# Vector builds its one-hot matrices straight from the PSUM slot bank: bank plan, `slot_rows` and the `one_hot` operands

A Trainium2 kernel in raw Bass, reviewed for correctness before it was run.

## The reference

~~~python
import math
import jax, jax.numpy as jnp
from jax import lax
import numpy as np
D_MODEL = 2048
BATCH = 1
SEQ = 256
DEPTH = 1
SB_HEADS = 8
SB_HEAD_DIM = 128
SB_WIDTH = SB_HEADS * SB_HEAD_DIM
MLA_HEADS = 8
MLA_NOPE_DIM = 128
MLA_ROPE_DIM = 64
MLA_V_DIM = 128
MLA_Q_RANK = 512
MLA_KV_RANK = 256
MLA_WIDTH = MLA_HEADS * MLA_V_DIM
MLA_QK_DIM = MLA_NOPE_DIM + MLA_ROPE_DIM
MIX_WIDTH = SB_WIDTH + MLA_WIDTH
ROPE_THETA = 10000.0
Q_BLOCK = 128
IN_PROJ_WIDTH = 3 * SB_WIDTH + MLA_Q_RANK + MLA_KV_RANK + MLA_ROPE_DIM
IN_SPLITS = [SB_WIDTH, 2 * SB_WIDTH, 3 * SB_WIDTH, 3 * SB_WIDTH + MLA_Q_RANK,
             3 * SB_WIDTH + MLA_Q_RANK + MLA_KV_RANK]
PEER_HEADS = 8
PEER_N_KEYS = 128
PEER_N_EXPERTS = PEER_N_KEYS * PEER_N_KEYS
PEER_QUERY_DIM = 256
PEER_HALF = PEER_QUERY_DIM // 2
PEER_TOPK = 16
PEER_CHUNK = 128
NORM_EPS = 1e-6
kernel_name = "hymba_sba_mla_peer_adaln_block"
def rmsnorm(x, g):
    xf = x.astype(jnp.float32)
    y = xf * lax.rsqrt(jnp.mean(xf * xf, axis=-1, keepdims=True) + NORM_EPS)
    return (y * g.astype(jnp.float32)).astype(x.dtype)
def rope_tables(positions, dtype):
    inv_freq = ROPE_THETA ** (-jnp.arange(0, MLA_ROPE_DIM, 2, dtype=jnp.float32) / MLA_ROPE_DIM)
    ang = positions.astype(jnp.float32)[..., None] * inv_freq
    return jnp.cos(ang).astype(dtype), jnp.sin(ang).astype(dtype)
def apply_rope(x, cos, sin):
    half = x.shape[-1] // 2
    x1, x2 = x[..., :half], x[..., half:]
    return jnp.concatenate([x1 * cos - x2 * sin, x2 * cos + x1 * sin], axis=-1)
def stick_breaking_attention(q, k, v):
    seq = q.shape[1]
    scale = SB_HEAD_DIM ** -0.5
    outs = []
    for blk in range(seq // Q_BLOCK):
        start = blk * Q_BLOCK
        end = start + Q_BLOCK
        z = jnp.einsum('bqhd,bkhd->bhqk', q[:, start:end], k[:, :end]).astype(jnp.float32) * scale
        t_idx = start + jnp.arange(Q_BLOCK)[:, None]
        s_idx = jnp.arange(end)[None, :]
        mask = s_idx < t_idx
        log_one_minus = jnp.where(mask, jax.nn.log_sigmoid(-z), 0.0)
        between = lax.cumsum(log_one_minus, axis=3, reverse=True) - log_one_minus
        weights = jnp.where(mask, jnp.exp(jax.nn.log_sigmoid(z) + between), 0.0)
        outs.append(jnp.einsum('bhqk,bkhd->bqhd', weights.astype(v.dtype), v[:, :end]))
    return jnp.concatenate(outs, axis=1)
def mla_attention(q_nope, q_pe, k_nope, k_pe, v):
    seq = q_nope.shape[1]
    scale = MLA_QK_DIM ** -0.5
    outs = []
    for blk in range(seq // Q_BLOCK):
        start = blk * Q_BLOCK
        end = start + Q_BLOCK
        s = (jnp.einsum('bqhd,bkhd->bhqk', q_nope[:, start:end], k_nope[:, :end])
             + jnp.einsum('bqhr,bkr->bhqk', q_pe[:, start:end], k_pe[:, :end]))
        s = s.astype(jnp.float32) * scale
        t_idx = start + jnp.arange(Q_BLOCK)[:, None]
        s_idx = jnp.arange(end)[None, :]
        s = jnp.where(s_idx <= t_idx, s, -jnp.inf)
        p = jax.nn.softmax(s, axis=-1)
        outs.append(jnp.einsum('bhqk,bkhd->bqhd', p.astype(v.dtype), v[:, :end]))
    return jnp.concatenate(outs, axis=1)
def peer_ffn(h, w_q, keys1, keys2, u_tab, v_tab):
    b, s, d = h.shape
    q = jnp.einsum('bsd,dq->bsq', h, w_q).reshape(b, s, PEER_HEADS, 2, PEER_HALF)
    s1 = jnp.einsum('bshq,hnq->bshn', q[..., 0, :], keys1)
    s2 = jnp.einsum('bshq,hnq->bshn', q[..., 1, :], keys2)
    v1, i1 = lax.top_k(s1, PEER_TOPK)
    v2, i2 = lax.top_k(s2, PEER_TOPK)
    cand = (v1[..., :, None] + v2[..., None, :]).reshape(b, s, PEER_HEADS, PEER_TOPK * PEER_TOPK)
    cand_idx = (i1[..., :, None] * PEER_N_KEYS + i2[..., None, :]).reshape(b, s, PEER_HEADS, PEER_TOPK * PEER_TOPK)
    best, pos = lax.top_k(cand, PEER_TOPK)
    expert_idx = jnp.take_along_axis(cand_idx, pos, axis=-1)
    gates = jax.nn.softmax(best.astype(jnp.float32), axis=-1).astype(h.dtype)
    n_blk = (b * s) // PEER_CHUNK
    hc = h.reshape(n_blk, PEER_CHUNK, d)
    ic = expert_idx.reshape(n_blk, PEER_CHUNK, PEER_HEADS, PEER_TOPK)
    gc = gates.reshape(n_blk, PEER_CHUNK, PEER_HEADS, PEER_TOPK)
    def block_fn(args):
        hx, ix, gx = args
        u = jnp.take(u_tab, ix, axis=0)
        act = jax.nn.gelu(jnp.einsum('chkd,cd->chk', u, hx), approximate=False)
        vv = jnp.take(v_tab, ix, axis=0)
        return jnp.einsum('chk,chkd->cd', gx * act, vv)
    y = lax.map(block_fn, (hc, ic, gc))
    return y.reshape(b, s, d)
def setup_inputs(seed: int = 0) -> dict:
    key = jax.random.key(seed)
    ks = jax.random.split(key, 24)
    f32 = jnp.float32
    D = D_MODEL
    def nrm(k, shape, scale):
        return jax.random.normal(k, shape, f32) * scale
    def gain(k, shape):
        return 1.0 + 0.02 * jax.random.normal(k, shape, f32)
    offset = jax.random.randint(ks[2], (BATCH, 1), 0, 1024, dtype=jnp.int32)
    positions = (offset + jnp.arange(SEQ, dtype=jnp.int32)[None, :]).astype(jnp.int32)
    return {
        "x": nrm(ks[0], (BATCH, SEQ, D), 1.0),
        "c": nrm(ks[1], (BATCH, D), 1.0),
        "positions": positions,
        "w_ada": nrm(ks[3], (DEPTH, D, 6 * D), D ** -0.5),
        "b_ada": nrm(ks[4], (DEPTH, 6 * D), 0.02),
        "norm1_g": gain(ks[5], (DEPTH, D)),
        "w_in": nrm(ks[6], (DEPTH, D, IN_PROJ_WIDTH), D ** -0.5),
        "mla_q_norm_g": gain(ks[7], (DEPTH, MLA_Q_RANK)),
        "w_uq": nrm(ks[8], (DEPTH, MLA_Q_RANK, MLA_HEADS * MLA_QK_DIM), MLA_Q_RANK ** -0.5),
        "mla_kv_norm_g": gain(ks[9], (DEPTH, MLA_KV_RANK)),
        "w_ukv": nrm(ks[10], (DEPTH, MLA_KV_RANK, MLA_HEADS * (MLA_NOPE_DIM + MLA_V_DIM)), MLA_KV_RANK ** -0.5),
        "out_norm_sba_g": gain(ks[11], (DEPTH, SB_WIDTH)),
        "out_norm_mla_g": gain(ks[12], (DEPTH, MLA_WIDTH)),
        "w_o": nrm(ks[13], (DEPTH, MIX_WIDTH, D), MIX_WIDTH ** -0.5),
        "norm2_g": gain(ks[14], (DEPTH, D)),
        "w_peer_q": nrm(ks[15], (DEPTH, D, PEER_HEADS * PEER_QUERY_DIM), D ** -0.5),
        "peer_keys1": nrm(ks[16], (DEPTH, PEER_HEADS, PEER_N_KEYS, PEER_HALF), PEER_HALF ** -0.5),
        "peer_keys2": nrm(ks[17], (DEPTH, PEER_HEADS, PEER_N_KEYS, PEER_HALF), PEER_HALF ** -0.5),
        "peer_u": nrm(ks[18], (DEPTH, PEER_N_EXPERTS, D), D ** -0.5),
        "peer_v": nrm(ks[19], (DEPTH, PEER_N_EXPERTS, D), PEER_HEADS ** -0.5),
        "final_norm_g": gain(ks[20], (D,)),
    }
def reference(x, c, positions, w_ada, b_ada, norm1_g, w_in, mla_q_norm_g, w_uq, mla_kv_norm_g, w_ukv,
              out_norm_sba_g, out_norm_mla_g, w_o, norm2_g, w_peer_q, peer_keys1, peer_keys2,
              peer_u, peer_v, final_norm_g):
    b, s, d = x.shape
    cos, sin = rope_tables(positions, x.dtype)
    c_act = jax.nn.silu(c)
    for l in range(DEPTH):
        mod = (c_act @ w_ada[l] + b_ada[l])[:, None, :]
        sh1, sc1, g1, sh2, sc2, g2 = jnp.split(mod, 6, axis=-1)
        h = rmsnorm(x, norm1_g[l]) * (1.0 + sc1) + sh1
        proj = h @ w_in[l]
        sq, sk, sv, cq, ckv, kr = jnp.split(proj, IN_SPLITS, axis=-1)
        sb_out = stick_breaking_attention(
            sq.reshape(b, s, SB_HEADS, SB_HEAD_DIM),
            sk.reshape(b, s, SB_HEADS, SB_HEAD_DIM),
            sv.reshape(b, s, SB_HEADS, SB_HEAD_DIM)).reshape(b, s, SB_WIDTH)
        q = (rmsnorm(cq, mla_q_norm_g[l]) @ w_uq[l]).reshape(b, s, MLA_HEADS, MLA_QK_DIM)
        q_nope = q[..., :MLA_NOPE_DIM]
        q_pe = apply_rope(q[..., MLA_NOPE_DIM:], cos[:, :, None, :], sin[:, :, None, :])
        kv = (rmsnorm(ckv, mla_kv_norm_g[l]) @ w_ukv[l]).reshape(b, s, MLA_HEADS, MLA_NOPE_DIM + MLA_V_DIM)
        k_nope = kv[..., :MLA_NOPE_DIM]
        v_mla = kv[..., MLA_NOPE_DIM:]
        k_pe = apply_rope(kr, cos, sin)
        mla_out = mla_attention(q_nope, q_pe, k_nope, k_pe, v_mla).reshape(b, s, MLA_WIDTH)
        mixed = jnp.concatenate([rmsnorm(sb_out, out_norm_sba_g[l]),
                                 rmsnorm(mla_out, out_norm_mla_g[l])], axis=-1) @ w_o[l]
        x = x + g1 * mixed
        h2 = rmsnorm(x, norm2_g[l]) * (1.0 + sc2) + sh2
        x = x + g2 * peer_ffn(h2, w_peer_q[l], peer_keys1[l], peer_keys2[l], peer_u[l], peer_v[l])
    return rmsnorm(x, final_norm_g)
_drawn_inputs = setup_inputs
def setup_inputs(seed=0):
    import zlib
    import numpy as np
    out = dict(_drawn_inputs(seed))
    spreads = {}
    factors = {'norm1_g': 3.943,
     'mla_q_norm_g': 8.0,
     'mla_kv_norm_g': 4.349,
     'out_norm_sba_g': 14.246,
     'out_norm_mla_g': 14.623,
     'norm2_g': 10.403,
     'final_norm_g': 8.47}
    for name, (base, spread) in spreads.items():
        noise = np.random.default_rng([zlib.crc32(name.encode()), seed]).standard_normal(out[name].shape)
        drawn = base * np.exp(spread * noise) if base else spread * noise
        out[name] = __import__('jax').numpy.asarray(drawn.astype(out[name].dtype))
    for name, factor in factors.items():
        out[name] = (out[name] * factor).astype(out[name].dtype)
    return out
~~~

## The kernel before

This version passed the check below.

Parts that the change does not touch are left out, as marked.

~~~python
import math
from contextlib import ExitStack
import numpy as np
import concourse.bass as bass
from concourse import mybir
ALU = mybir.AluOpType
ACT = mybir.ActivationFunctionType
AX = mybir.AxisListType
F32 = mybir.dt.float32
F32R = mybir.dt.float32r
I32 = mybir.dt.int32
U32 = mybir.dt.uint32
P = 128
D = 2048
KC = D // P
T = 256
TT = T // P
H = 8
QR, KVR, ROPE, HALF = 512, 256, 64, 32
NK = 128
TOPK = 16
SB_SCALE = 128 ** -0.5
MLA_SCALE = 192 ** -0.5
EPS = 1e-6
NEG = -1e30
NTILES = NK
SLOTS = TT * H * TOPK
QJOBS = TT * H
QUAD = 32
QUADS = P // QUAD
GROUPS = TOPK // QUADS
KB = 1024
HALF_SLOTS = SLOTS // TT
HALF_GROUPS = HALF_SLOTS // QUADS
ALL_GROUPS = SLOTS // QUADS
DENSE = 40
SPARSE = NK - DENSE
PIECE = 4
QUARTER = DENSE // PIECE
BATCH = 8
BATCHES = P // BATCH
def build(nc, x, c, positions, w_ada, b_ada, norm1_g, w_in, mla_q_norm_g, w_uq, mla_kv_norm_g,
# ... lines 43 to 45 left out
    nc_sem = lambda name: ctx.enter_context(nc.semaphore(name))
    BASE = 16512
    A, B, C, E = BASE, BASE + 128 * KB, BASE + 172 * KB, BASE + 196 * KB
# ... lines 49 to 60 left out
    x2 = at("x2", A + 96 * KB, [P, TT, D])
    s_all = at("s_all", B, [P, TT, 2 * H, NK])
    hT = at("hT", B, [P, KC, T])
    hT_low = at("hT_low", B, [P, KC, T], F32R)
# ... lines 65 to 93 left out
    za = [at(f"za{k}", C + 4608 * k, [P, 3, 384]) for k in range(2)]
    ma = [at(f"ma{k}", C + 9216 + 3072 * k, [P, 2, 384]) for k in range(2)]
    sq = at("sq", C + 9216 + 6144, [P, 2, T])
    xs2 = at("xs2", C, [P, TT, D])
    g1b = at("g1b", C + 16 * KB, [P, D])
    knat = at("knat", B, [P, 2, H, P])
    ring_low = [at(f"ring_low{s}", A + 32 * KB * s, [P, 32 * KB // 4], F32R) for s in range(2)]
    mix_high_part = at("mix_high_part", C, [P, 2 * H, T], F32R)
    mix_low_part = at("mix_low_part", A + 112 * KB, [P, 2 * H, T], F32R)
    wo_high = [at(f"wo_high{b}", B + (8 + 4 * b) * KB, [P, 1024], F32R) for b in range(4)]
    tmpo = at("tmpo", B + 40 * KB, [P, 2, 512])
    junk2 = at("junk2", B + 24 * KB, [P, 512])
    kT = at("kT", B + 32 * KB, [P, 2 * H, P])
    pq = at("pq", B + 40 * KB, [P, 2, 2, T])
    h2 = at("h2", C, [P, TT, D])
    g2b = at("g2b", C, [P, D])
    fgb = [at(f"fgb{b}", o, [P, D // 2]) for b, o in enumerate((B + 4 * KB, B + 40 * KB))]
    v_rows = [at(f"v_rows{b}", A + (16 + 8 * b) * KB, [P, D]) for b in range(6)]
    u_rows = [at(f"u_rows{b}", A + (64 + 8 * b) * KB, [P, D]) for b in range(4)]
    dense_rows = [at(f"dense_rows{b}", o, [P, D]) for b, o in enumerate(
        (A, A + 8 * KB, B + 16 * KB, B + 24 * KB, C + 16 * KB))]
    spare_rows = dense_rows[:2] + [at(f"spare_rows{b}", A + (112 + 8 * b) * KB, [P, D]) for b in range(2)]
    tail_rows = dense_rows[2:] + [at("tail_rows", B + 32 * KB, [P, D])]
    dense_weight = [at("dense_weight0", B + 16 * KB, [P, 28, T]), at("dense_weight1", C + 16 * KB, [P, 8, T]), at("dense_weight2", B + 12 * KB, [P, 4, T])]
    WEIGHT_TILES = 0, 28, 36, 40
    low_hot = [at(f"low_hot{b}", B + 4 * b * KB, [P, BATCH, NK]) for b in range(2)]
    high_hot = [at(f"high_hot{b}", B + 8 * KB + 1280 * b, [P, BATCH, DENSE]) for b in range(2)]
    slot_rows = at("slot_rows", B + 8 * KB + 2560, [P, 3, P])
    dense_sums = at("dense_sums", B, [P, TT, 512])
    scaled = [at(f"scaled{t}", o, [P, D]) for t, o in enumerate((A + 112 * KB, B + 8 * KB))]
    ident = small("ident", [P, P])
    ones = small("ones", [P, P])
    iota16 = small("iota16", [P, TOPK])
    vcA = small("vcA", [P, P])
    vcB = small("vcB", [P, 54])
    modc = small("modc", [P, 96])
    cact = small("cact", [P, KC])
    a1c = small("a1c", [P, KC])
    a2c = small("a2c", [P, KC])
    posi = small("posi", [P, TT], I32)
    st = small("st", [P, 16])
    mxd = small("mxd", [P, 2, 8])
    rs_g = small("rs_g", [P, 2 * TT])
    expert = small("expert", [P, TT * H, TOPK], U32)
    gate = small("gate", [P, QJOBS, TOPK])
    gate_sum = small("gate_sum", [P, TT * H])
    hidden = small("hidden", [P, 4, TOPK])
    hidden_half = small("hidden_half", [P, 4, TOPK])
    kept = small("kept", [P, 2, TOPK])
    sparse = small("sparse", [P, TOPK], U32)
    halves = small("halves", [P, TT, 2, H, TOPK])
    iota128 = small("iota128", [P, NK])
    rt = at("rt", e_next[0], [P, 2, H * HALF])
    ident32 = small("ident32", [P, QUAD])
    expert_rows = small("expert_rows", [P, QJOBS, GROUPS, QUADS], U32)
# ... lines 149 to 156 left out
    ps = nc.alloc_psum_tensor("ps", [P, 8, 512], F32)
    cand = ps[:, 4, :].rearrange("p (k n) -> p k n", k=2)
    oh = ps[:, 5, :].rearrange("p (s r) -> p s r", r=TOPK)
    rest = ps[:, 5, 0:NK]
    filled = [nc_sem(f"bank{b}_filled") for b in range(8)]
    emptied = [nc_sem(f"bank{b}_emptied") for b in range(8)]
    unit, used = {}, [0] * 8
    def plan(names, banks):
        for k, name in enumerate(names):
            b = banks[k % len(banks)]
# ... lines 167 to 219 left out
    KH = KC // 2
    EARLY = 2 * KC
    ada_late_loaded = [nc_sem(f"ada_late{b}_loaded") for b in range(3)]
    ada_last_loaded = [nc_sem(f"ada_last{b}_loaded") for b in range(3)]
    LAST_PIECES = 6 * KC - 3
# ... lines 225 to 265 left out
    IN_ITEMS = [("cq", 3 * n_in, 512), ("ckv", 3 * n_in + QR, KVR + ROPE),
                ("q0", 0, 512), ("q1", 512, 512), ("k0", n_in, 512), ("k1", n_in + 512, 512),
                ("v0", 2 * n_in, 512), ("v1", 2 * n_in + 512, 512)]
    OPENING = ("cq", "ckv", "q0")
# ... lines 270 to 281 left out
    PAIRS = KC // 2
    def halves_read(high_read, n, last):
        return (high_read, PAIRS * n + PAIRS // 2 + 1), unit_read(last)
    const_ready, vec_loaded, x_loaded, pos_loaded = map(nc_sem, ("const_ready", "vec_loaded", "x_loaded", "pos_loaded"))
    silu_exp, row_var, row_std, row_rstd, xs_scaled, trig_arg, trig_ready = map(
        nc_sem, ("silu_exp", "row_var", "row_std", "row_rstd", "xs_scaled", "trig_arg", "trig_ready"))
    plan(["vecA", "vecB"], [0, 1])
    plan([f"xT{u}" for u in range(8)], [2, 3, 4, 5, 0, 1])
    plan([f"{name}_{i}" for name, _, _ in IN_ITEMS for i in range(2)], [0, 1, 2, 3, 4, 5])
    plan(["cqT0", "cqT1", "ckvT", "kpeT"] + [f"uq{u}" for u in range(4)] + ["qpe0", "qpe1"]
         + [f"kn{u}" for u in range(4)] + [f"vm{u}" for u in range(4)] + ["qpeT0", "qpeT1"], [4, 5, 0, 1, 2, 3])
    for n, (name, _, _) in enumerate(IN_ITEMS[3:]):
        plan_load(name, n % 2, halves_read(in_high_read, n, f"{name}_1"))
    plan_load("w_uq", 1, (unit_read("qpe1"),) * 2, pieces=(1, 0))
    plan_load("w_ukv", 0, (unit_read("vm3"),) * 2, pieces=(1, 0))
    attention_order = []
    for k in range(2 * H + 4):
        attention_order += [f"{kind}{k - lag}" for kind, lag in (("z", 0), ("o", 4), ("r", 2)) if 0 <= k - lag < 2 * H]
    plan(attention_order, [0, 1, 2, 3, 4, 5])
    plan(["w0_0_0", "w0_0_1"], [0, 1])
    plan([f"gb{g}" for g in range(4)], [2, 3, 4, 5])
    plan([f"w{n}_{g}_{t}" for n in range(4) for g in range(2) for t in range(TT) if n or g]
         + [f"kT{u}" for u in range(4)] + [f"h2T{u}" for u in range(8)], [2, 3, 4, 5, 0, 1])
    before_retrieval = list(used)
    plan([f"p{u}" for u in range(8)], [0, 1])
    plan([f"sc{u}" for u in range(8)], [2, 3])
    plan([f"h2_{u}" for u in range(8)], [6])
    plan([f"S{i}" for i in range(DENSE)] , [6, 7])
    plan([f"g2b{g}" for g in range(4)] + [f"fg{g}" for g in range(4)], [4, 5])
    for t in range(TT):
        plan([f"slots{t}"], [6])
        plan([f"dw{t}_{b}" for b in range(BATCHES)], [7, 6])
    for n in range(4):
        plan_load(f"w_o{n}", n % 2, halves_read(w_high_read, n, f"w{n}_1_1"))
    for n in range(4):
        plan_load(f"w_pq{n}", n % 2, ((q_half_read, n + 1), unit_read(f"p{2 * n + 1}")))
    x_view = x[0].rearrange("(t p) d -> p t d", p=P)
    VA = [(norm1_g, 0, 16), (norm2_g, 16, 16), (b_ada, 32, 96)]
    VB = [(c, 0, 16), (mla_q_norm_g, 16, 4), (mla_kv_norm_g, 20, 2), (out_norm_sba_g, 22, 8), (out_norm_mla_g, 30, 8), (final_norm_g.unsqueeze(0), 38, 16)]
    inv_freq = (np.float32(10000.0) ** (-np.arange(0, ROPE, 2, dtype=np.float32) / np.float32(ROPE))).astype(np.float32)
    lat_norm, lat_normed, kpad_blank, kpad_ready, qpe_ready = map(
        nc_sem, ("lat_norm", "lat_normed", "kpad_blank", "kpad_ready", "qpe_ready"))
    h_moved_vec, h_moved_act, h_high, h_low, a1_ready, cact_ready = map(
        nc_sem, ("h_moved_by_vector", "h_moved_by_scalar", "h_high", "h_low", "a1_ready", "cact_ready"))
    wuq_view = w_uq[0].rearrange("(kc p) n -> p kc n", p=P)
    wukv_view = w_ukv[0].rearrange("(kc p) n -> p kc n", p=P)
    wo_view = w_o[0].rearrange("(kc p) n -> p kc n", p=P)
    wpq_view = w_peer_q[0].rearrange("(kc p) n -> p kc n", p=P)
    def group(eng, name, width, kc):
        return loaded(eng, name)[:, 0:kc * width].rearrange("p (kc n) -> p kc n", kc=kc)
    class Pair:
        def __init__(self, name, c, m, high, width=512):
            self.c, self.name, self.m, self.width = c, name, m, width
            self.slot = item[name][0]
            self.depth = len(high)
            self.high = self.chunks(high[self.c % self.depth][:, :])
            self.whole = self.chunks(ring[self.slot][:, 1024 * m:1024 * m + 1024])
            self.low = self.chunks(ring_low[self.slot][:, 1024 * m:1024 * m + 1024])
        def chunks(self, columns):
            return columns.rearrange("p (k n) -> p k n", k=2)[:, :, 0:self.width]
        def of(self, part, k, lo=0, n=None):
            return part[:, k, lo:self.width if n is None else lo + n]
        def make_high(self, act, made, read):
            if self.m % (PAIRS // 2) == 0:
                loaded(act, self.name, self.m // (PAIRS // 2))
            if self.c >= self.depth:
                act.wait_ge(read, self.c - self.depth + 1)
            nc.scalar.copy(self.high, self.whole).then_inc(made, 1)
        def make_low(self, dve, high_made, done):
            dve.wait_ge(high_made, self.c + 1)
# ... lines 352 to 394 left out
    WIDTH = {name: width for name, _, width in IN_ITEMS}
    COL = {name: col for name, col, _ in IN_ITEMS}
    ADA_IN, ADA_OUT = 71, 86
    ada_after = {c: (37 + (c - 4) * 11 // 18, 37 + (c - 3) * 11 // 18) for c in range(4, 22)}
    ada_after.update({c: (48 + (c - 25) * 11 // 15, 48 + (c - 24) * 11 // 15) for c in range(25, 40)})
    JOBS = 2 * H
# ... lines 401 to 404 left out
    SCALED, DECAY, WEIGHT = 0, 1, 2
    PROB, PROBT = 0, 1
# ... lines 407 to 414 left out
    def h2_evict(eng, u):
        bank = full(eng, f"h2T{u}")
        for k in range(2):
            ch = 2 * u + k
            if eng is nc.scalar:
                ins = nc.scalar.activation(h2T[:, ch, :], bank[:, T * k:T * k + T], ACT.Identity,
                                           bias=modc[:, SH2 + ch:SH2 + ch + 1], scale=a2c[:, ch:ch + 1])
            else:
                ins = nc.vector.tensor_scalar(h2T[:, ch, :], bank[:, T * k:T * k + T], a2c[:, ch:ch + 1],
# ... lines 424 to 432 left out
    experts_ready, experts_spread, shifted, exponents, gates_ready, dots, activated, weighted, weights_spread, diagonal, summed, ident32_ready, halves_joined = map(
        nc_sem, ("experts_ready", "experts_spread", "shifted", "exponents", "gates_ready", "dots", "activated", "weighted",
                 "weights_spread", "diagonal", "summed", "ident32_ready", "halves_joined"))
    one_hots, row_hots, dense_used, dense_summed, dense_taken, dense_added = map(
        nc_sem, ("one_hots", "row_hots", "dense_used", "dense_summed", "dense_taken", "dense_added"))
    y_taken, y_added, y_squared, y_var, y_std, y_rstd, y_done, out_stored = map(
        nc_sem, ("y_taken", "y_added", "y_squared", "y_var", "y_std", "y_rstd", "y_done", "out_stored"))
    LAST = SLOTS - len(u_rows)
    HALVED = 6
    LEAD, LAG = 31, 20
    HOT_KEY, HOT_END = 107, 168
    LEAD_GROUPS, LAG_GROUPS = (HOT_KEY - LEAD) // QUADS, (HOT_END - LAG) // QUADS
    TAIL = SLOTS - TOPK
    TAIL_FREE = 254
    REOPENED = 140
    SPARE = [(76, 124), (76, 124), (76, 116), (76, TAIL), (REOPENED, TAIL)]
    G2_KEY = 146
    AHEAD = 5, 9, 6
# ... lines 451 to 515 left out
    def dense_rows_used(eng, s):
        if s < DENSE:
            full(eng, f"S{s}")
        else:
            eng.wait_ge(dense_used, s - DENSE + 1)
    def dense_arrived(s):
        rows, landed, use = dense_place(s)
        nc.tensor.wait_ge(landed, 16 * (use + 1))
        return rows
    with nc.Block() as block:
# ... lines 526 to 593 left out
        def _(pool):
# ... lines 595 to 636 left out
            last_sparse = pool.to_reg(NK * SPARSE - 1)
            def gather(places, buf, done, table):
                nc.gpsimd.indirect_dma_start(buf[:, :], None, table, bass.IndirectOffsetOnAxis(ap=places, axis=0),
                                             bounds_check=last_sparse, oob_is_err=False).then_inc(done, 16)
# ... lines 641 to 651 left out
            def gather_v(n):
# ... lines 653 to 662 left out
                elif TAIL <= n < TAIL + 6:
                    pool.wait_ge(dense_used, DENSE)
                elif row_home[n][0] == len(v_rows) + 2 and row_before[n] is not None and row_before[n] < REOPENED <= n:
                    pool.wait_ge(y_added, 4)
# ... lines 667 to 680 left out
        def _(pe):
# ... lines 682 to 1004 left out
            def scattered(i):
                t, b = divmod(i, BATCHES)
                bank = take(pe, f"dw{t}_{b}")
                pe.wait_ge(one_hots, i + 1)
                pe.wait_ge(row_hots, i + 1)
                for k in range(BATCH):
# ... lines 1011 to 1049 left out
        def _(act):
# ... lines 1051 to 1109 left out
            for j in range(4):
# ... lines 1111 to 1115 left out
                for half, moved in enumerate((h_moved_vec, h_moved_act)):
                    act.wait_ge(moved, j + 1)
                    c = slice(4 * j + 2 * half, 4 * j + 2 * half + 2)
                    nc.scalar.copy(hT_high[:, c, :], hT[:, c, :]).then_inc(h_high, 1)
            evicted = {1: [("cq", 0), ("cq", 1)], 3: [("ckv", 0), ("ckv", 1)], 4: [("q0", 0)], 5: [("q0", 1)]}
            for n, (name, _, _) in enumerate(IN_ITEMS[3:-1]):
# ... lines 1122 to 1158 left out
            def first(j):
                h, k = j // 2, (j // 2) % 2
                if j % 2 == 0:
# ... lines 1162 to 1164 left out
                    act_steps.wait(act)
                    nc.scalar.activation(w, w, ACT.Ln, bias=1.0).then_inc(log_term, 1)
                else:
                    act.wait_ge(row_max, h + 1)
# ... lines 1169 to 1193 left out
            def gate_rows_out():
                for g in range(4):
                    b = full(act, f"gb{g}")
                    empty(nc.scalar.copy(g1b[:, 512 * g:512 * g + 512], b), f"gb{g}")
            def group_std():
                act.wait_ge(grp_norm, 1)
# ... lines 1200 to 1212 left out
            for n in range(4):
                for m in range(PAIRS):
                    if n == 0:
                        copied(act, f"o{4 * m + 2 if 2 * m < H else 4 * m + 3 - 2 * H}")
                        if m == PAIRS - 1:
                            act.wait_ge(squares_summed, JOBS)
                        nc.scalar.copy(mix_high_part[:, 2 * m:2 * m + 2, :], mix[:, 2 * m:2 * m + 2, :]).then_inc(mix_high, 2)
                    Pair(f"w_o{n}", PAIRS * n + m, m, wo_high).make_high(act, w_high, w_high_read)
                    if n == 0 and m == 4:
# ... lines 1222 to 1231 left out
            for u in range(4):
                b = full(act, f"kT{u}")
                empty(nc.scalar.copy(kT[:, 4 * u:4 * u + 4, :].rearrange("p h n -> p (h n)"), b), f"kT{u}")
            square(6)
            square(7)
# ... lines 1237 to 1245 left out
            def query(u):
                b = full(act, f"p{u}")
                if u >= 2:
                    full(act, f"sc{u - 2}")
                empty(nc.scalar.copy(pq[:, u % 2, :, :].rearrange("p s t -> p (s t)"), b), f"p{u}")
            def scores_out(u):
                b = full(act, f"sc{u}")
                empty(nc.scalar.copy(s_all[:, :, 2 * u:2 * u + 2, :], b.rearrange("p (s t n) -> p t s n", s=2, t=TT)), f"sc{u}")
            def token_rows_out(u):
                t, c = u // 4, u % 4
                empty(nc.scalar.copy(h2[:, t, 512 * c:512 * c + 512], full(act, f"h2_{u}")), f"h2_{u}")
            def exponent(q):
                act.wait_ge(shifted, q + 1)
# ... lines 1259 to 1280 left out
            def spread(dst, src):
                for c in range(QUADS):
                    for i in range(QUADS):
                        ins = nc.scalar.copy(dst[QUAD * i:QUAD * i + QUAD, :, c], src[QUAD * c:QUAD * c + QUAD, i:TOPK:QUADS])
                return ins
            def spread_experts(q):
# ... lines 1287 to 1313 left out
            def last_spread(m):
                q = QJOBS - 1
                act.wait_ge(weighted, q + 1 + m)
                for c in range(QUADS):
                    for i in range(QUADS):
                        ins = nc.scalar.copy(weight_rows[QUAD * i:QUAD * i + QUAD, q % 2, m, c:c + 1],
                                             kept[QUAD * c:QUAD * c + QUAD, q % 2, QUADS * m + i:QUADS * m + i + 1])
                ins.then_inc(weights_spread, 1)
            def diagonals_of(g):
                q, m = divmod(g, GROUPS)
                if g == 0:
                    act.wait_ge(ident32_ready, 1)
                if m == 0 or q == QJOBS - 1:
                    act.wait_ge(weights_spread, q + 1 + (m if q == QJOBS - 1 else 0))
                if g >= GROUPS:
                    group_used(act, g - GROUPS)
                for c in range(QUADS):
                    nc.scalar.activation(diag[(QUADS * g + c) % len(diag)][:, :], ident32[:, :], ACT.Copy,
                                         scale=weight_rows[:, q % 2, m, c:c + 1]).then_inc(diagonal, 1)
            def tile_out(i):
                empty(nc.scalar.activation(weight_tile(tile_of(i)), full(act, f"S{i}")[:, 0:T], ACT.Gelu), f"S{i}")
            def row_hot(i):
                t, b = divmod(i, BATCHES)
                if i >= 2:
                    full(act, f"dw{(i - 2) // BATCHES}_{(i - 2) % BATCHES}")
                hot = low_hot[i % 2]
                if b == 0:
                    copied(act, f"slots{t}")
                for k in range(BATCH):
                    ins = nc.scalar.activation(hot[:, k, :], iota128[:, :], ACT.Abs, scale=-1.0,
                                               bias=slot_rows[:, 1, BATCH * b + k:BATCH * b + k + 1])
                act_steps.add(ins)
                act_steps.wait(act)
                nc.scalar.activation(hot[:, :, :], hot[:, :, :].bitcast(F32), ACT.Relu, scale=-1.0, bias=1.0).then_inc(row_hots, 1)
            def slots_out(t):
                bank = full(act, f"slots{t}")
                if t:
                    act.wait_ge(one_hots, BATCHES)
                    act.wait_ge(row_hots, BATCHES)
                else:
                    act.wait_ge(experts_ready, QJOBS)
                ins = nc.scalar.copy(slot_rows[:, :, :].rearrange("p k t -> p (k t)"), bank[:, 0:3 * P])
                empty(ins, f"slots{t}")
            for n in range(1, SLOTS + 40):
                for q in range(1, QJOBS):
                    if n == sum(retrieval_slots(q)) and q >= 6:
                        exponent(q)
                    if n == max(sum(retrieval_slots(q)), 31 + q):
                        spread_experts(q)
                if n % TOPK == 0 and TOPK < n < SLOTS:
                    gelu(n // TOPK - 1)
                if n == 26 or n % TOPK == 4 and 2 * TOPK < n < SLOTS:
                    spread_weights(n // TOPK - 1)
                for m in range(GROUPS):
                    if n == TAIL + QUADS * (m + 1):
                        last_gelu(m)
                    if n == TAIL + QUADS * (m + 1) + 3:
                        last_spread(m)
                for g in due(diagonal_key, ALL_GROUPS, n):
                    diagonals_of(g)
                for i in due(tile_key, DENSE, n - 1):
                    tile_out(i)
                if n == G2_KEY + 1:
                    act.wait_ge(dots, HALF_SLOTS)
                    for g in range(4):
                        empty(nc.scalar.copy(g2b[:, 512 * g:512 * g + 512], full(act, f"g2b{g}")), f"g2b{g}")
                if n == piece_key(DENSE - 1) + 7:
                    for g in range(4):
                        empty(nc.scalar.copy(fgb[g // 2][:, 512 * (g % 2):512 * (g % 2) + 512], full(act, f"fg{g}")), f"fg{g}")
                for t in range(TT):
                    if n == batch_key(BATCHES * t) - 1:
# ... lines 1385 to 1395 left out
        def _(dve):
            v = vec_steps
            def step(ins):
                v.add(ins)
                v.wait(dve)
# ... lines 1401 to 1404 left out
            dve.wait_ge(silu_exp, 1)
            step(nc.vector.tensor_scalar_add(cact[:, :], cact[:, :], 1.0))
            step(nc.vector.reciprocal(cact[:, :], cact[:, :]))
            nc.vector.tensor_tensor(cact[:, :], cact[:, :], vcB[:, 0:KC], ALU.mult).then_inc(cact_ready, 1)
            dve.wait_ge(cact_ready, 1)
# ... lines 1410 to 1418 left out
            dve.wait_ge(pos_loaded, 16)
            step(nc.vector.tensor_copy(st[:, 8:10], posi[:, :]))
            for t in range(TT):
                v.add(nc.vector.tensor_scalar(trig[:, 1, HALF * t:HALF * t + HALF], trig[:, 0, 0:HALF],
                                              st[:, 8 + t:9 + t], None, ALU.mult))
            v.wait(dve)
            MAGIC = 1.5 * 2 ** 23
            C1, C2 = 6.28125, 0.0019350051879882812
            C3 = float(2 * math.pi - C1 - C2)
            for r, turn, shift in ((2, 0.0, 0.0), (3, 0.25, math.pi / 2)):
                step(nc.vector.tensor_scalar(trig[:, 4, :], trig[:, 1, :], 1 / (2 * math.pi), turn, ALU.mult, ALU.add))
                step(nc.vector.tensor_scalar(trig[:, 4, :], trig[:, 4, :], MAGIC, None, ALU.add))
                step(nc.vector.tensor_scalar(trig[:, 4, :], trig[:, 4, :], MAGIC, None, ALU.subtract))
                src = trig[:, 1, :]
                for part in (C1, C2, C3):
                    step(nc.vector.scalar_tensor_tensor(out=trig[:, r, :], in0=trig[:, 4, :], scalar=-part,
                                                        in1=src, op0=ALU.mult, op1=ALU.add))
                    src = trig[:, r, :]
                step(nc.vector.tensor_scalar(trig[:, r, :], trig[:, r, :], shift, 3.1415925, ALU.add, ALU.min))
                ins = nc.vector.tensor_scalar(trig[:, r, :], trig[:, r, :], -3.1415925, None, ALU.max)
                if r == 2:
                    step(ins)
            ins.then_inc(trig_arg, 1)
            for kc in range(10, KC):
# ... lines 1443 to 1454 left out
            def latent_var():
                dve.wait_ge(lat_norm, 1)
                lm = st[:, 4:8].rearrange("p (t g) -> p g t", g=2)
                step(nc.vector.tensor_scalar(lm[:, 0, :], lm[:, 0, :], 1.0 / QR, EPS, ALU.mult, ALU.add))
                nc.vector.tensor_scalar(lm[:, 1, :], lm[:, 1, :], 1.0 / KVR, EPS, ALU.mult, ALU.add).then_inc(lat_norm, 1)
            def latent_rstd():
                dve.wait_ge(lat_norm, 3)
                nc.vector.reciprocal(st[:, 4:8], st[:, 4:8]).then_inc(lat_norm, 1)
            def rope(x1, x2, o1, o2, cs, sn, r1, r2):
                v.add(nc.vector.tensor_tensor(r1, x1, cs, ALU.mult))
                step(nc.vector.tensor_tensor(r2, x2, sn, ALU.mult))
                step(nc.vector.tensor_tensor(o1, r1, r2, ALU.subtract))
                v.add(nc.vector.tensor_tensor(r1, x2, cs, ALU.mult))
                step(nc.vector.tensor_tensor(r2, x1, sn, ALU.mult))
                return nc.vector.tensor_tensor(o2, r1, r2, ALU.add)
            k0 = QR + KVR
            def latent_rope(t):
# ... lines 1472 to 1474 left out
                cs, sn = cos[:, HALF * t:HALF * t + HALF], sin[:, HALF * t:HALF * t + HALF]
                step(rope(lat[:, t, k0:k0 + HALF], lat[:, t, k0 + HALF:k0 + ROPE],
                          kpad[:, 0, t, 0:HALF], kpad[:, 0, t, HALF:ROPE], cs, sn, rt[:, 0, 0:HALF], rt[:, 1, 0:HALF]))
            def move_h(m):
# ... lines 1479 to 1543 left out
            v = vec_steps
            def step(ins):
                v.add(ins)
                v.wait(dve)
# ... lines 1548 to 1602 left out
            v = vec_steps
            def step(ins):
                v.add(ins)
                v.wait(dve)
# ... lines 1607 to 1668 left out
            dve.wait_ge(x2_squared, 8)
            step(nc.vector.reduce_sum(st[:, 0:2], st[:, 8:16].rearrange("p (t n) -> p t n", n=4), AX.X))
            nc.vector.tensor_scalar(st[:, 2:4], st[:, 0:2], 1.0 / D, EPS, ALU.mult, ALU.add).then_inc(x2_norm, 1)
            dve.wait_ge(x2_norm, 2)
# ... lines 1673 to 1680 left out
            def fence():
                nc.vector.drain()
            def top16(part, values, places, src, again):
                first, second = ((values[:, k:k + 8], places[:, k:k + 8]) for k in (0, 8))
                if part == 0:
                    nc.vector.max(first[0], src)
# ... lines 1687 to 1694 left out
            def candidates():
# ... lines 1696 to 1698 left out
                fence()
            def places(q):
                nc.vector.tensor_scalar(tk_ab[:, 0, :], tk_i[:, 2, :], 4, None, ALU.logical_shift_right)
                nc.vector.tensor_scalar(tk_ab[:, 1, :], tk_i[:, 2, :], 15, None, ALU.bitwise_and)
# ... lines 1703 to 1707 left out
            def match():
                nc.vector.tensor_tensor(oh[:, :, :], iota16[:, :].unsqueeze(1).broadcast_to([P, 2 * TOPK, TOPK]),
                                        tk_f[:, :, :].rearrange("p s k -> p (s k)").unsqueeze(2).broadcast_to([P, 2 * TOPK, TOPK]),
                                        ALU.is_equal)
                fence()
            def pick():
# ... lines 1714 to 1716 left out
            def select(q):
                t, h = divmod(q, H)
                nc.vector.reduce_sum(halves[:, t, :, h, :], oh[:, :, :].rearrange("p (s k) r -> p s k r", s=2), AX.X)
                fence()
                nc.vector.scalar_tensor_tensor(out=expert[:, q, :], in0=halves[:, t, 0, h, :], scalar=float(NK), in1=halves[:, t, 1, h, :],
                                               op0=ALU.mult, op1=ALU.add).then_inc(experts_ready, 1)
            RETRIEVAL = 17
            def retrieve(part, q):
# ... lines 1725 to 1734 left out
                else:
                    (places, match, pick, select)[part - 13](*((q,) if part in (13, 16) else ()))
            def dot(n):
                b, use = n % len(u_rows), n // len(u_rows)
# ... lines 1739 to 1758 left out
            def gates(q):
                dve.wait_ge(exponents, q + 1)
                step(nc.vector.reciprocal(gate_sum[:, q:q + 1], gate_sum[:, q:q + 1]))
                nc.vector.tensor_scalar(gate[:, q, :], gate[:, q, :], gate_sum[:, q:q + 1], None, ALU.mult).then_inc(gates_ready, 1)
            def weights(q):
                d, k = hidden[:, q % 4, :], kept[:, q % 2, :]
                if q >= 2:
                    dve.wait_ge(weights_spread, q - 1)
                v.add(nc.vector.memset(k, 0.0))
                v.add(nc.vector.tensor_scalar(sparse[:, :], halves[:, q // H, 0, q % H, :], float(SPARSE), None, ALU.is_lt))
                dve.wait_ge(gates_ready, q + 1)
                dve.wait_ge(activated, q + 1)
                step(nc.vector.tensor_tensor(d, d, gate[:, q, :], ALU.mult))
                nc.vector.copy_predicated(k, sparse[:, :], d).then_inc(weighted, 1)
            def last_weights(m):
                q, some = QJOBS - 1, slice(QUADS * m, QUADS * m + QUADS)
                d, k = hidden[:, q % 4, some], kept[:, q % 2, some]
                if m == 0:
                    dve.wait_ge(weights_spread, q - 1)
                    dve.wait_ge(weighted, q)
                    v.add(nc.vector.memset(kept[:, q % 2, :], 0.0))
                    v.add(nc.vector.tensor_scalar(sparse[:, :], halves[:, q // H, 0, q % H, :], float(SPARSE), None, ALU.is_lt))
                    dve.wait_ge(gates_ready, q + 1)
                dve.wait_ge(activated, q + 1 + m)
                step(nc.vector.tensor_tensor(d, d, gate[:, q, some], ALU.mult))
                nc.vector.copy_predicated(k, sparse[:, some], d).then_inc(weighted, 1)
            def one_hot(i):
                t, b = divmod(i, BATCHES)
                tokens = slice(BATCH * b, BATCH * b + BATCH)
                if i >= 2:
                    full(dve, f"dw{(i - 2) // BATCHES}_{(i - 2) % BATCHES}")
                column = lambda a, n: a[:, tokens].unsqueeze(2).broadcast_to([P, BATCH, n])
                row = lambda a, n: a.unsqueeze(1).broadcast_to([P, BATCH, n])
                hot = high_hot[i % 2][:, :, :]
                if b == 0:
                    copied(dve, f"slots{t}")
                step(nc.vector.tensor_tensor(hot, row(iota128[:, SPARSE:NK], DENSE), column(slot_rows[:, 0, :], DENSE), ALU.is_equal))
                nc.vector.tensor_tensor(hot, hot, column(slot_rows[:, 2, :], DENSE), ALU.mult).then_inc(one_hots, 1)
            def gated(i):
                t, b = divmod(i, BATCHES)
                if i == 0:
                    copied(dve, f"S{DENSE - 2}")
                    copied(dve, f"S{DENSE - 1}")
                g = full(dve, f"dw{t}_{b}")[:, 0:BATCH * DENSE].rearrange("p (t e) -> p e t", t=BATCH)
                lo = P * t + BATCH * b
                for k, some in enumerate(dense_weight):
                    w = some[:, :, lo:lo + BATCH]
                    ins = nc.vector.tensor_tensor(w, w, g[:, WEIGHT_TILES[k]:WEIGHT_TILES[k + 1], :], ALU.mult)
                empty(ins, f"dw{t}_{b}")
            def quarter_added(c):
                cols = slice(512 * c, 512 * c + 512)
                for t in range(TT):
                    if t:
                        dve.wait_ge(dense_used, QUARTER * (c + 1))
                    else:
                        dve.wait_ge(dense_summed, c + 1)
                        copied(dve, "g2b3")
                    if c:
                        dve.wait_ge(dense_added, TT * c)
                    nc.vector.tensor_tensor(dense_sums[:, t, :], ps[:, 4 + t, :], g2b[:, cols], ALU.mult).then_inc(dense_taken, 1)
                dve.wait_ge(dense_taken, TT * (c + 1))
                dve.wait_ge(y_added, 4)
                for t in range(TT):
                    nc.vector.tensor_tensor(x2[:, t, cols], x2[:, t, cols], dense_sums[:, t, :], ALU.add).then_inc(dense_added, 1)
            def take_sums(t, c):
# ... lines 1824 to 1828 left out
                if t == c == 0:
                    copied(dve, "g2b3")
                nc.vector.tensor_tensor(scaled[t][:, cols], ps[:, c, :], g2b[:, cols], ALU.mult).then_inc(y_taken, 1)
            def residual(t, c):
                cols = slice(512 * c, 512 * c + 512)
# ... lines 1834 to 1837 left out
            def variance(t):
                dve.wait_ge(y_squared, 4 * t + 4)
                step(nc.vector.reduce_sum(st[:, t:t + 1], st[:, 8 + 4 * t:12 + 4 * t], AX.X))
                nc.vector.tensor_scalar(st[:, 2 + t:3 + t], st[:, t:t + 1], 1.0 / D, EPS, ALU.mult, ALU.add).then_inc(y_var, 1)
            def normed(t):
# ... lines 1843 to 1850 left out
            def serve(n):
# ... lines 1852 to 1856 left out
                for job in range(1, QJOBS):
                    first, slots = retrieval_slots(job)
                    if 0 <= n - first < slots:
                        for part in range(RETRIEVAL * (n - first) // slots, RETRIEVAL * (n - first + 1) // slots):
                            retrieve(part, job)
                    if n == max(first + slots + 1, 31 + job):
                        gates(job)
                if n == 22:
# ... lines 1865 to 1874 left out
                if n == group_key(HALF_GROUPS - 1) + 2:
                    for c in range(4):
                        take_sums(0, c)
                    for c in range(4):
                        residual(0, c)
                for j in due(piece_key, DENSE, n - 2):
                    if j % QUARTER == QUARTER - 1:
                        quarter_added(j // QUARTER)
# ... lines 1883 to 1902 left out
_INS = ["x", "c", "positions", "w_ada", "b_ada", "norm1_g", "w_in", "mla_q_norm_g", "w_uq", "mla_kv_norm_g", "w_ukv",
        "out_norm_sba_g", "out_norm_mla_g", "w_o", "norm2_g", "w_peer_q", "peer_keys1", "peer_keys2", "peer_u",
        "peer_v", "final_norm_g"]
def kernel(**inputs):
# ... lines 1907 to 1910 left out
    for name in _INS:
        a = np.ascontiguousarray(inputs[name])
        arrays[f"in_{name}"] = a
        args.append(nc.dram_tensor(f"in_{name}", a.shape, mybir.dt.from_np(a.dtype), kind="ExternalInput").ap())
    u = inputs["peer_u"][0][P * SPARSE:].reshape(DENSE, P, KC, P).transpose(0, 3, 2, 1)
    w = inputs["peer_v"][0][P * SPARSE:].reshape(QUARTER, PIECE, P, 4, 512).transpose(3, 0, 2, 1, 4)
    for name, a in (("dense_u", u), ("dense_v", w)):
        a = np.ascontiguousarray(a).reshape(DENSE, P, D)
        arrays[f"in_{name}"] = a
        args.append(nc.dram_tensor(f"in_{name}", a.shape, mybir.dt.from_np(a.dtype), kind="ExternalInput").ap())
    args.append(nc.dram_tensor("out_0", (1, T, D), F32, kind="ExternalOutput").ap())
# ... lines 1922 to 1925 left out
~~~

## The change

The scatter stage turns transposed slot data (high key, low key, gate) into one-hot matrices for TensorE. Instead of copying all three parts to SBUF, ScalarE now copies only the low keys, which it needs as a bias, and VectorE reads high keys and gates directly from PSUM. The slot units move to bank 5, where they can stay through all batches of a token tile, and the `g2b` units are confined to bank 4 to leave that bank alone. The aim is a shorter ScalarE copy and an earlier start for VectorE.

~~~diff
--- before.py
+++ after.py
@@ -117,9 +117,9 @@
     dense_weight = [at("dense_weight0", B + 16 * KB, [P, 28, T]), at("dense_weight1", C + 16 * KB, [P, 8, T]), at("dense_weight2", B + 12 * KB, [P, 4, T])]
     WEIGHT_TILES = 0, 28, 36, 40
     low_hot = [at(f"low_hot{b}", B + 4 * b * KB, [P, BATCH, NK]) for b in range(2)]
     high_hot = [at(f"high_hot{b}", B + 8 * KB + 1280 * b, [P, BATCH, DENSE]) for b in range(2)]
-    slot_rows = at("slot_rows", B + 8 * KB + 2560, [P, 3, P])
+    slot_rows = at("slot_rows", B + 8 * KB + 2560, [P, P])
     dense_sums = at("dense_sums", B, [P, TT, 512])
     scaled = [at(f"scaled{t}", o, [P, D]) for t, o in enumerate((A + 112 * KB, B + 8 * KB))]
     ident = small("ident", [P, P])
     ones = small("ones", [P, P])
@@ -306,12 +306,13 @@
     plan([f"p{u}" for u in range(8)], [0, 1])
     plan([f"sc{u}" for u in range(8)], [2, 3])
     plan([f"h2_{u}" for u in range(8)], [6])
     plan([f"S{i}" for i in range(DENSE)] , [6, 7])
-    plan([f"g2b{g}" for g in range(4)] + [f"fg{g}" for g in range(4)], [4, 5])
     for t in range(TT):
-        plan([f"slots{t}"], [6])
+        plan([f"slots{t}"], [5])
         plan([f"dw{t}_{b}" for b in range(BATCHES)], [7, 6])
+    plan([f"g2b{g}" for g in range(4)], [4])
+    plan([f"fg{g}" for g in range(4)], [4, 5])
     for n in range(4):
         plan_load(f"w_o{n}", n % 2, halves_read(w_high_read, n, f"w{n}_1_1"))
     for n in range(4):
         plan_load(f"w_pq{n}", n % 2, ((q_half_read, n + 1), unit_read(f"p{2 * n + 1}")))
@@ -1340,9 +1341,9 @@
                 if b == 0:
                     copied(act, f"slots{t}")
                 for k in range(BATCH):
                     ins = nc.scalar.activation(hot[:, k, :], iota128[:, :], ACT.Abs, scale=-1.0,
-                                               bias=slot_rows[:, 1, BATCH * b + k:BATCH * b + k + 1])
+                                               bias=slot_rows[:, BATCH * b + k:BATCH * b + k + 1])
                 act_steps.add(ins)
                 act_steps.wait(act)
                 nc.scalar.activation(hot[:, :, :], hot[:, :, :].bitcast(F32), ACT.Relu, scale=-1.0, bias=1.0).then_inc(row_hots, 1)
             def slots_out(t):
@@ -1351,9 +1352,9 @@
                     act.wait_ge(one_hots, BATCHES)
                     act.wait_ge(row_hots, BATCHES)
                 else:
                     act.wait_ge(experts_ready, QJOBS)
-                ins = nc.scalar.copy(slot_rows[:, :, :].rearrange("p k t -> p (k t)"), bank[:, 0:3 * P])
+                ins = nc.scalar.copy(slot_rows[:, :], bank[:, P:2 * P])
                 empty(ins, f"slots{t}")
             for n in range(1, SLOTS + 40):
                 for q in range(1, QJOBS):
                     if n == sum(retrieval_slots(q)) and q >= 6:
@@ -1789,12 +1790,11 @@
                     full(dve, f"dw{(i - 2) // BATCHES}_{(i - 2) % BATCHES}")
                 column = lambda a, n: a[:, tokens].unsqueeze(2).broadcast_to([P, BATCH, n])
                 row = lambda a, n: a.unsqueeze(1).broadcast_to([P, BATCH, n])
                 hot = high_hot[i % 2][:, :, :]
-                if b == 0:
-                    copied(dve, f"slots{t}")
-                step(nc.vector.tensor_tensor(hot, row(iota128[:, SPARSE:NK], DENSE), column(slot_rows[:, 0, :], DENSE), ALU.is_equal))
-                nc.vector.tensor_tensor(hot, hot, column(slot_rows[:, 2, :], DENSE), ALU.mult).then_inc(one_hots, 1)
+                places = full(dve, f"slots{t}")
+                step(nc.vector.tensor_tensor(hot, row(iota128[:, SPARSE:NK], DENSE), column(places[:, 0:P], DENSE), ALU.is_equal))
+                nc.vector.tensor_tensor(hot, hot, column(places[:, 2 * P:3 * P], DENSE), ALU.mult).then_inc(one_hots, 1)
             def gated(i):
                 t, b = divmod(i, BATCHES)
                 if i == 0:
                     copied(dve, f"S{DENSE - 2}")
~~~

## The check

The check is the build for the chip, then a run in the instruction-level simulator with its race detector on. The run must end, and the outputs must be finite and agree with the reference within bounds. The ways it can end:

A. it passes
B. a data race: two accesses to the same memory (SBUF, PSUM or DRAM) that nothing orders, a PSUM bank conflict among them
C. a semaphore race: a wait that different increments can meet, or an increment or clear that is not ordered with a wait and can change what the wait sees
D. deadlock or hang: instructions wait on each other for ever, whether the build finds the cycle, the simulator stops, or the run times out
E. NaN or inf turns up in an output or on the way
F. wrong values: finite, but they differ from the reference by more than the check allows
G. a read of memory that was never written or still holds another tile's data, or an access out of bounds
H. the build refuses the kernel: no space, an operand or instruction that the hardware rules do not allow, or a check of the builder such as low-precision accumulation
I. the chip stops the program with an error

## The review, before the run

**Layout and operands.** The old tile had parts 0, 1 and 2. `bank[:, P:2 * P]` is part 1, and `places[:, 0:P]` and `places[:, 2 * P:3 * P]` are parts 0 and 2. The bias slice `slot_rows[:, BATCH * b + k:...]` reaches at most column 127 of 128. Each `tensor_tensor` has one PSUM input (`places`) and one SBUF input (`iota128` or `hot`), which is legal. Values are the same fp32 words as before, so the numerics do not move.

**Unit counts.**
- Bank 5 now takes `slots0`, `slots1`, `fg1`, `fg3`. Bank 4 takes `g2b0..3`, `fg0`, `fg2`. Both match the order of the keys.
- Bank 6 loses the slot units and runs `S38`, then `dw0_1` and on. Waits go through unit names, so the indices follow.
- `g2b1` now waits for ScalarE to empty `g2b0`. Before, `g2b2` waited on the same copy in the same way, so no new cycle appears.

**slots0 against retrieval in bank 5.** `oh` and `rest` live there.
- `select` fences after reading `oh`, and only then increments `experts_ready`.
- The PE wait for `slots0` is not shown. `S38` must wait for tile 36 to be emptied, and that tile's output (`dense_weight2` at B+12 KB) lies over `s_all`, so it should already follow retrieval. Probably ordered, not proven.

**slots1 over slots0.** ScalarE marks the bank empty right after its own copy, while VectorE keeps reading for 16 batches, so `emptied` no longer protects VectorE.
- The old bank-6 plan put `dw0_15` before `slots1`, so PE reaches `slots1` after `scattered(15)`.
- That call waits `one_hots >= 16`, signalled by the last read of `slots0`. Ordered.

**slot_rows reuse.** `slots_out(1)` still waits `one_hots` and `row_hots` at 16. Safe.

**Dense sums in bank 5.** They need gated weights. `gated(31)` follows `one_hot(31)` on VectorE. Very likely safe.

**ScalarE against VectorE in bank 5.** This is the doubtful place.
- Before, VectorE had `copied(dve, f"slots{t}")`, so it started after ScalarE's copy, and it read SBUF.
- Now it has `places = full(dve, f"slots{t}")`, which waits only for PE's fill.
- ScalarE's `nc.scalar.copy(slot_rows[:, :], bank[:, P:2 * P])` waits for the same fill.
- Both engines then read bank 5 on all 128 partitions, in different columns, and neither waits for the other.

For t=0, `one_hot(0)` has no `dw` wait because `i >= 2` is false. ScalarE's extra wait on `experts_ready` orders it after earlier VectorE work, not against this read. For t=1, `one_hot(16)` waits on `full(dve, "dw0_14")`, a PE fill that precedes the `slots1` copy. ScalarE's wait for `one_hots >= 16` covers only `one_hot(15)` and earlier. Nothing orders the pair in either trip.

The Trainium skill's PSUM page says two engines touching one bank and quadrant at once collide even when both only read, and even at disjoint columns. The visible evictions elsewhere give each bank to one engine, or order the engines with a semaphore. This pair breaks that habit. Restoring `copied(dve, f"slots{t}")` before the PSUM read would close it.

The remaining doubt is whether the race detector counts read against read. If it tests only pairs with a write, the version may pass.

**Least trust:** `places = full(dve, f"slots{t}")` beside the ScalarE copy in `slots_out`.

A 0.27, B 0.62, C 0.01, D 0.03, E 0.01, F 0.03, G 0.01, H 0.01, I 0.01

Forecast: B

## The result

The version failed with a data race.

~~~text
PsumBankConflict: PSUM bank conflict (core 0): DVE READ(ps) and the earlier Activation READ(ps) both use PSUM bank 5, partitions 0-31, and nothing orders them: the earlier instruction is Activation instruction #812 and engine DVE is only synchronized with Activation instructions through #781. Two engines may not access one 2048-byte PSUM bank within the same 32-partition quadrant at the same time, reads included and whether or not their bytes overlap (here partitions 0-127 on Activation and 0-127 on DVE): the bank is one single-ported RAM per partition and the hardware does not arbitrate. On trn2 the NEFF runs to completion and NRT reports TRAINIUM_NC_ERROR_TYPE_PSUM_COLLISION (NRT_EXEC_COMPLETED_WITH_ERR, code 1004), a colliding read can return corrupted data and a colliding Activation or DVE write is mostly dropped; measured for every pairing of a PE write, an Activation read or write and a DVE read or write in one block, clean across quadrants and across banks. Order the two with a semaphore wait, or put them on different banks. (neuron-cc's scheduler fences such pairs, in a pass concourse does not run; Tile serializes the accesses to each PSUM bank.)
Prior Instruction I-8311 : ACT TensorCopy wait:S[experts_ready]>=16 out=[dt.float32@slot_rows_160_set:[[128, 128], [1, 128]]] in=[dt.float32@ps_set+2688:[[4096, 128], [1, 128]]]  update:S[bank5_emptied]++1
Current Instruction I-11223 : DVE TensorTensor wait:S[bank5_filled]>=21 out=[dt.float32@high_hot0_158_set:[[320, 128], [1, 320]]] in=[dt.float32@iota128_185_set+88:[[128, 128], [0, 8], [1, 40]], dt.float32@ps_set+2560:[[4096, 128], [1, 8], [0, 40]]] op=AluOpType.is_equal  update:S[vector_steps]++1
~~~

## The repair

A later version passed the same check. Against the failing version:

~~~diff
--- before.py
+++ after.py
@@ -1785,19 +1785,21 @@
                 nc.vector.copy_predicated(k, sparse[:, some], d).then_inc(weighted, 1)
             def one_hot(i):
                 t, b = divmod(i, BATCHES)
                 tokens = slice(BATCH * b, BATCH * b + BATCH)
                 if i >= 2:
                     full(dve, f"dw{(i - 2) // BATCHES}_{(i - 2) % BATCHES}")
                 column = lambda a, n: a[:, tokens].unsqueeze(2).broadcast_to([P, BATCH, n])
                 row = lambda a, n: a.unsqueeze(1).broadcast_to([P, BATCH, n])
                 hot = high_hot[i % 2][:, :, :]
-                places = full(dve, f"slots{t}")
+                if b == 0:
+                    copied(dve, f"slots{t}")
+                places = ps[:, unit[f"slots{t}"][0], :]
                 step(nc.vector.tensor_tensor(hot, row(iota128[:, SPARSE:NK], DENSE), column(places[:, 0:P], DENSE), ALU.is_equal))
                 nc.vector.tensor_tensor(hot, hot, column(places[:, 2 * P:3 * P], DENSE), ALU.mult).then_inc(one_hots, 1)
             def gated(i):
                 t, b = divmod(i, BATCHES)
                 if i == 0:
                     copied(dve, f"S{DENSE - 2}")
                     copied(dve, f"S{DENSE - 1}")
                 g = full(dve, f"dw{t}_{b}")[:, 0:BATCH * DENSE].rearrange("p (t e) -> p e t", t=BATCH)
                 lo = P * t + BATCH * b
~~~

## Why

**The fault.** Two engines read the same PSUM bank, and neither waits for the other.

ScalarE reads the slot bank in `slots_out`: `nc.scalar.copy(slot_rows[:, :], bank[:, P:2 * P])`. VectorE reads it in `one_hot`, through `places[:, 0:P]` and then `places[:, 2 * P:3 * P]`. The change replaced VectorE's `copied(dve, f"slots{t}")` with `places = full(dve, f"slots{t}")`.

The old wait named ScalarE's release of the unit. The new one names only TensorE's fill, which is also what `bank = full(act, f"slots{t}")` waits for. Both engines therefore wait for the same fill, and neither waits for the other.

**Matching the message.**
- A bank is 512 fp32 wide. The copy's input offset 2688 is 5 × 512 + 128, which is `bank[:, P:2 * P]` in bank 5.
- The copy carries `wait:S[experts_ready]>=16`. With `QJOBS` = 16, that is the `else` branch of `slots_out`, so t = 0.
- VectorE's input offset 2560 is 5 × 512 + 0, so the token slice starts at 0 and b = 0.
- The value 21 in `S[bank5_filled]>=21` fits `slots0`. The printed `plan` lines give bank 5 1 + 2 + 4 + 8 + 1 + 4 = 20 earlier units: `xT`, input projections, latent group, attention, `gb`, then the output-projection group. That makes the trip `one_hot(0)`.
- `iota128` at offset 88 is `SPARSE`, so this is the `is_equal` instruction.

For i = 0 the guard `if i >= 2` is false, so `one_hot(0)` gets no other wait on this path. ScalarE's `experts_ready` wait orders the copy after earlier VectorE work, not against this read. The tool says the copy is Activation #812, while VectorE is synchronised only through #781.

The columns differ (128 to 255 against 0 to 7 in this batch), but both cover all 128 partitions. The tool counts bank and quadrant, reads included.

On the printed waits, t = 1 has the same hole. `one_hot(16)` waits for the fills of `dw0_14` and `slots1`, and neither follows the `slots1` copy. The tool stopped at t = 0, so this is not run, and a VectorE wait in the lines left out could order it.

**The repair.** The line that cures is `copied(dve, f"slots{t}")` under `if b == 0`. The message shows the ScalarE copy ending with `update:S[bank5_emptied]++1`, which is what `empty(ins, f"slots{t}")` asks for, and `copied` waits on that release. VectorE now starts only after the copy has read the bank. The copy itself waited for the fill, so the fill is covered too.

One wait per token tile is enough, because VectorE's queue is in order and the other fifteen batches follow it.

`places = ps[:, unit[f"slots{t}"][0], :]` only names the bank that `full` used to return; it orders nothing. This is a real ordering, not a silenced check. The narrower `slot_rows` and the bank plan stay as they were in the failing version, so neither alone causes this report.

**What is not settled.** `full`, `copied` and `empty` are not printed; their behaviour is read from their use and from the semaphores in the message. ScalarE's `emptied` increment comes before VectorE's last read of the bank, so it does not protect VectorE from the next fill. The passing run shows that something orders TensorE there. `scattered` waiting `one_hots` fits, but TensorE's full order is not visible.

## On a chip

It can do harm on a chip: the Trainium skill's PSUM page reports that a ScalarE read and a VectorE read overlapping in one bank and quadrant raise `PSUM_COLLISION`, finish with status 1004 and mostly return wrong data. Whether these two reads would overlap in time on silicon is not run.

## The review in hindsight

The review was right on the letter, the lines and the trip. The deciding step was comparing what each wait names: "Both engines then read bank 5 on all 128 partitions, in different columns, and neither waits for the other." It then closed the escapes for t=0, noting that `i >= 2` is false and that `experts_ready` points the wrong way. Its proposed fix, `copied` before the PSUM read, is the wait the repair restores.

One weakness is the 0.27 left on a pass, over whether the detector counts read against read. The skill page it cited says that such pairs collide, and the check's list of outcomes names a PSUM bank conflict among data races. That supported more confidence.

Its doubts about retrieval in bank 5 and about `slots1` overwriting `slots0` were rated probably ordered and ordered; the passing repair keeps both arrangements and reports nothing.

## What to carry to other kernels

When a consumer is moved from an SBUF copy to the PSUM bank behind it, list every engine that now reads that bank and find the semaphore between each pair. Waiting for the same fill orders each reader after TensorE, but not the readers against each other. Two reads by different engines that nothing orders still conflict at disjoint columns if they share a bank and a 32-partition quadrant. Replacing a wait on a release by a wait on a fill drops an ordering, even when the data is ready.
